# A change to a kernel

A Trainium2 kernel in Tile for eight cores. Each change is traced through the code before it is run; then its result is given, and at the end why.

## The inputs

From the reference program:

~~~python
D_MODEL = 2048
BATCH = 1
SEQ = 256
DEPTH = 1
D_MIX = D_MODEL
ATTN_HEADS = 8
HEAD_DIM = 128
D_ATTN = ATTN_HEADS * HEAD_DIM
SGU_GROUPS = 8
SGU_GROUP_DIM = (D_MIX - D_ATTN) // SGU_GROUPS
D_SGU = SGU_GROUPS * SGU_GROUP_DIM
D_IN = 3 * D_ATTN + 2 * D_SGU
MOBA_BLOCK = 256
MOBA_TOPK = 3
Q_CHUNK = 32
SGU_CHUNK = 128
D_FF = 5632
EPS = 1e-6
NEG_INF = -1e30
kernel_name = 'hymba_moba_sgu_macaron'
_drawn_inputs = setup_float32
def setup_float32(seed: int = 0) -> dict:
    key = jax.random.key(0)
    ks = jax.random.split(key, 20)
    n = lambda k, shape, s: jax.random.normal(k, shape, jnp.float32) * s
    gain = lambda k, shape: 1.0 + 0.05 * jax.random.normal(k, shape, jnp.float32)
    L = DEPTH
    return {
        'x': n(ks[0], (BATCH, SEQ, D_MODEL), 1.0),
        'ffn1_norm': gain(ks[1], (L, D_MODEL)),
        'ffn1_w_gate': n(ks[2], (L, D_MODEL, D_FF), D_MODEL ** -0.5),
        'ffn1_w_up': n(ks[3], (L, D_MODEL, D_FF), D_MODEL ** -0.5),
        'ffn1_w_down': n(ks[4], (L, D_FF, D_MODEL), D_FF ** -0.5),
        'mix_norm': gain(ks[5], (L, D_MODEL)),
        'w_in': n(ks[6], (L, D_MODEL, D_IN), D_MODEL ** -0.5),
        'q_norm': gain(ks[7], (L, HEAD_DIM)),
        'k_norm': gain(ks[8], (L, HEAD_DIM)),
        'sgu_ln_gain': gain(ks[9], (L, D_SGU)),
        'sgu_ln_bias': n(ks[10], (L, D_SGU), 0.02),
        'sgu_w_spatial': n(ks[11], (L, SGU_GROUPS, SGU_CHUNK, SGU_CHUNK), 0.5 * SGU_CHUNK ** -0.5),
        'sgu_b_spatial': 1.0 + 0.1 * jax.random.normal(ks[12], (L, SGU_GROUPS, SGU_CHUNK), jnp.float32),
        'attn_out_gain': gain(ks[13], (L, D_ATTN)),
        'sgu_out_gain': gain(ks[14], (L, D_SGU)),
        'w_out': n(ks[15], (L, D_MIX, D_MODEL), D_MIX ** -0.5),
        'ffn2_norm': gain(ks[16], (L, D_MODEL)),
        'ffn2_w_gate': n(ks[17], (L, D_MODEL, D_FF), D_MODEL ** -0.5),
        'ffn2_w_up': n(ks[18], (L, D_MODEL, D_FF), D_MODEL ** -0.5),
        'ffn2_w_down': n(ks[19], (L, D_FF, D_MODEL), D_FF ** -0.5),
    }
def setup_float32(seed=0):
    import zlib
    import numpy as np
    out = dict(_drawn_inputs(seed))
    spreads = {}
    factors = {'sgu_ln_gain': 7.062, 'sgu_ln_bias': 34.419, 'ffn2_norm': 3.972}
    for name, (base, spread) in spreads.items():
        noise = np.random.default_rng([zlib.crc32(name.encode()), seed]).standard_normal(out[name].shape)
        drawn = base * np.exp(spread * noise) if base else spread * noise
        out[name] = __import__('jax').numpy.asarray(drawn.astype(out[name].dtype))
    for name, factor in factors.items():
        out[name] = (out[name] * factor).astype(out[name].dtype)
    return out
def setup_inputs():
    return {k: jnp.asarray(v).astype(jnp.bfloat16) for k, v in setup_float32(0).items()}
~~~

## The kernel

This version passes the check below. Parts that the changes do not touch are left out, as marked.

~~~python
import contextlib
from concourse import bass, mybir
F32 = mybir.dt.float32
BF16 = mybir.dt.bfloat16
ACT = mybir.ActivationFunctionType
ALU = mybir.AluOpType
AX = mybir.AxisListType
SH = ("core_a", "core_b", "hbm")
EPS = 1e-6
NEG = -1e30
D = 2048
FS = 704
# ... lines 13 to 24 left out
def kernel(tc, ins, outs):
    nc = tc.nc
    out = outs[0]
    groups = [list(range(8))]
    v, s, g, t = nc.vector, nc.scalar, nc.gpsimd, nc.tensor
    with contextlib.ExitStack() as st:
        pool = st.enter_context(tc.sbuf_pool(name="const", bufs=1))
        wp = st.enter_context(tc.sbuf_pool(name="weights", bufs=1))
        work = st.enter_context(tc.sbuf_pool(name="work", bufs=2))
        sm = st.enter_context(tc.sbuf_pool(name="small", bufs=2))
        pb = st.enter_context(tc.psum_pool(name="pb", bufs=1))
        def bank(tag, shape=(128, 512)):
            return pb.tile(list(shape), F32, name=f"bk{tag}", tag=tag)
        ntb = [0]
        def tbank(tag=None):
            ntb[0] += 1
            return pb.tile([128, 4, 128], BF16, name="tb", tag=tag or ("T" if ntb[0] % 2 else "X"))
        E = mybir.EngineType
        st.enter_context(tc.manual_schedule(engines={E.PE, E.SP, E.Activation, E.DVE, E.Pool}))
        ident = pool.tile([128, 128], BF16, name="ident")
        v.memset(ident[:], 1.0)
        g.affine_select(out=ident[:], in_=ident[:], pattern=[[-1, 128]], compare_op=ALU.is_equal, fill=0.0, base=0, channel_multiplier=1)
        one = pool.tile([128, 512], BF16, name="one")
        v.memset(one[:], 1.0)
# ... lines 49 to 55 left out
        loads, hold = [], []
# ... lines 57 to 60 left out
        def ld(out_, in_, depth=DEPTH):
            d = nc.sync.dma_start(out=out_, in_=in_)
            while hold:
                data_dep(d, hold.pop())
            if len(loads) >= depth:
                data_dep(d, loads[-depth])
            loads.append(d)
        gu = [wp.tile([128, 2, FS], BF16, name=f"gu{k}") for k in range(16)]
        dn = [wp.tile([128, D], BF16, name=f"dn{k}") for k in range(6)]
        def load_gu(n, k):
            for j, u in enumerate(("gate", "up")):
                yield ld(gu[k][:, j], ins[f"{n}_w_{u}"][0, k * 128:(k + 1) * 128, :], 4 if n == "ffn2" and k < 3 else DEPTH)
        def load_dn(n, k, c):
            r = 128 if k < 5 else 64
            ld(dn[k][0:r, c * 1024:(c + 1) * 1024], ins[f"{n}_w_down"][0, k * 128:k * 128 + r, c * 1024:(c + 1) * 1024], 4)
        def load_ffn2():
            for k in range(16):
                yield from load_gu("ffn2", k)
            for c in range(2):
                for k in range(6):
                    yield load_dn("ffn2", k, c)
        ld(xs[0][0][:], xv[:, 0, 0])
        for k in range(16):
            list(load_gu("ffn1", k))
            if k in (1, 4, 8):
                for h in range(2):
                    ld(xs[h][(k + 2) // 3][:], xv[:, h, (k + 2) // 3])
        for k in range(6):
            for c in range(2):
                load_dn("ffn1", k, c)
        pid = nc.sync.partition_id()
        w1 = [wp.tile([128, 3, 4, 128], BF16, name=f"w1{k}") for k in range(4)]
        w2 = [wp.tile([128, 2, 4, 128], BF16, name=f"w2{k}") for k in range(4)]
        wiv = ins["w_in"][0].rearrange("(k p) (j c) -> p j k c", p=128, j=5)
        for k in range(4):
            for i, j in ((0, 0), (1, 1), (2, 4)):
                ld(w1[k][:, i], wiv[:, j, 4 * k:4 * k + 4, bass.ds(pid * 128, 128)], 4)
        for k in range(4):
            for i, j in ((0, 2), (1, 3)):
                ld(w2[k][:, i], wiv[:, j, 4 * k:4 * k + 4, bass.ds(pid * 128, 128)], 4)
        wo = [wp.tile([128, 4, 256], BF16, name=f"wo{i}") for i in range(4)]
        wov = ins["w_out"][0].rearrange("(k p) (j c) -> p j k c", p=128, j=2)
        def load_wo():
            for i in range(4):
                for j in range(2):
                    yield ld(wo[i][:, :, j * 128:(j + 1) * 128], wov[:, j, 4 * i:4 * i + 4, bass.ds(pid * 128, 128)], 4)
        aT = [[pool.tile([128, 2, 128], BF16, name=f"aT{h}{i}") for i in range(3)] for h in range(2)]
        for h in range(2):
            v.memset(aT[h][2][64:128, 1], 0.0)
        v.memset(dn[5][64:128, :], 0.0)
        mask = pool.tile([128, 256], BF16, name="mask")
        v.memset(mask[:], 0.0)
        g.affine_select(out=mask[:], in_=mask[:], pattern=[[-1, 256]], compare_op=ALU.is_ge, fill=NEG, base=128, channel_multiplier=1)
        dm = pool.tile([128, 1], F32, name="dm")
        def table(func, after):
            s.activation(out=dm[:], in_=after, func=func)
        table(ACT.Silu, mhalf[:, 0:1])
        pw = bank("X")
        for _ in range(8):
            t.matmul(pw[:], lhsT=one[:, 0:128], rhs=one[:], start=True, stop=True)
        c1 = pool.tile([128, 16], F32, name="c1")
        p = tbank()
        t.transpose(out=p[:, 0, 0:16], in_=vec1[:], identity=ident[0:16, 0:16])
        v.tensor_copy(out=c1[:], in_=p[:, 0, 0:16])
        xT = [[pool.tile([128, 4, 128], BF16, name=f"xT{h}{c}", tag=f"xT{h}{c}") for c in range(4)] for h in range(2)]
        def x_t(h, c):
            p = tbank()
            for i in range(4):
                t.transpose(out=p[:, i], in_=xs[h][c][:, i * 128:(i + 1) * 128], identity=ident[:])
            v.tensor_tensor(out=xT[h][c][:], in0=p[:], in1=c1[:, 4 * c:4 * c + 4].unsqueeze(2).broadcast_to([128, 4, 128]), op=ALU.mult)
        def rsq(out_, in_, eps=EPS):
            v.tensor_scalar(out=out_, in0=in_, scalar1=eps, scalar2=None, op0=ALU.add)
            g.tensor_tensor(out=out_, in0=out_, in1=mhalf[:, 0:out_.shape[1]], op=ALU.pow)
        rs = {}
        xms = [pool.tile([128, 4], F32, name=f"xms{h}") for h in range(2)]
        def x_sq(h, c):
            junk = work.tile([128, 512], BF16, name="junk")
            s.activation(out=junk[:], in_=xs[h][c][:], func=ACT.Square, scale=D ** -0.5, accum_out=xms[h][:, c:c + 1])
        def x_stat(h):
            ms = sm.tile([128, 1], F32, name="ms")
            v.tensor_reduce(out=ms[:], in_=xms[h][:], axis=AX.X, op=ALU.add)
            rs[h] = sm.tile([128, 1], F32, name="rs0")
# ... lines 143 to 152 stand in the diff
            nsem[0] += 1
            inc = cc.remote_dma_broadcast_einops(dst, src, remote_sem=sem, **kw)
            cc.wait_inc(sem, inc, acquire=[dst])
        def a2a(dst, src):
            xch(dst[:], src[:], rearrange="R p S f -> S p R f")
        def ag(dst, src):
            xch(dst[:], src[:], repeat="R p f -> S p R f")
        def take(it, n):
            last = None
            for _ in range(n):
                e = next(it, it)
                if e is it:
                    break
                last = e
            return last
        def gu_steps(h, lhs, banks):
            for k in range(16):
                for (c0, c1_), b in zip(CH, banks):
                    n = c1_ - c0
                    t.matmul(b[:, 0:2 * n], lhsT=lhs(k), rhs=gu[k][:, :, c0:c1_], start=(k == 0), stop=(k == 15))
                    yield
        def act_pre(h, banks, r):
            a = work.tile([128, FS], BF16, name="a")
            act = work.tile([128, FS], BF16, name="act")
            for (c0, c1_), b in zip(CH, banks):
                n = c1_ - c0
                s.activation(out=a[:, c0:c1_], in_=b[:, 0:n], func=ACT.Silu, scale=r[:])
                v.scalar_tensor_tensor(out=act[:, c0:c1_], in0=b[:, n:2 * n], scalar=r[:], in1=a[:, c0:c1_], op0=ALU.mult, op1=ALU.mult)
            return a, act
        def act_tr(h, act, tag=None):
            for i, (c0, c1_) in enumerate(CH):
                p = tbank(tag)
                t.transpose(out=p[:, 0], in_=act[:, c0:c0 + 128], identity=ident[:])
                m = c1_ - c0 - 128
                t.transpose(out=p[0:m, 1], in_=act[:, c0 + 128:c1_], identity=ident[:])
                if i == 0:
                    s.copy(out=aT[h][0][:], in_=p[:, 0:2])
                elif i == 1:
                    v.tensor_copy(out=aT[h][1][:], in_=p[:, 0:2])
                else:
# ... lines 193 to 238 stand in the diff
        kT = [pool.tile([128, 128], BF16, name=f"kT{h}") for h in range(2)]
        vv = [pool.tile([128, 2, 128], BF16, name=f"vv{h}") for h in range(2)]
# ... lines 241 to 247 stand in the diff
        CG = 0.044715
        KG = (2 / 3.141592653589793) ** 0.5
        class Mix:
            def __init__(self, h, bs, bg, bo):
                self.h, self.n = h, h + 1
                self.bs, self.bo, self.bg = bs, bo, bg
                self.snd = work.tile([128, 260], BF16, name="msnd")
                self.nst = sm.tile([128, 2], F32, name="mst")
                self.jk = work.tile([128, 128], BF16, name="jk")
            def stat(self):
                h = self.h
                self.r, ms = gathered_rs(ag1[h], "rsm")
                self.em = sm.tile([128, 2], F32, name="em")
                for i, e in enumerate((EPS, 4 * EPS)):
                    v.tensor_scalar(out=self.em[:, i:i + 1], in0=ms[:], scalar1=EPS, scalar2=e, op0=ALU.add, op1=ALU.mult)
                self.rg = sm.tile([128, 1], F32, name="rg")
                v.tensor_scalar(out=self.rg[:], in0=self.r[:], scalar1=CG * KG, scalar2=None, op0=ALU.mult)
            def mask(self):
                n = self.n
                self.ps = bank(self.bs, (128, 256))
                t.matmul(self.ps[:, 0:128 * n], lhsT=ident[:], rhs=mask[:, 256 - 128 * n:256], start=True, stop=False)
            def qk(self, p, pg):
                self.pg = pg
                fs = []
                for j, nm in ((1, "fk"), (0, "fqr")):
                    ms2 = sm.tile([128, 1], F32, name="m" + nm)
                    s.activation(out=self.jk[:], in_=p[:, j], func=ACT.Square, scale=128 ** -0.5, accum_out=ms2[:])
                    f = sm.tile([128, 1], F32, name=nm)
                    v.tensor_scalar(out=f[:], in0=ms2[:], scalar1=self.em[:, 0:1], scalar2=None, op0=ALU.add)
                    g.tensor_tensor(out=f[:], in0=f[:], in1=mhalf[:, 0:1], op=ALU.pow)
                    fs.append(f)
                self.q = work.tile([128, 128], BF16, name="q")
                self.k = work.tile([128, 128], BF16, name="k")
                s.copy(out=self.q[:], in_=p[:, 0])
                v.tensor_scalar(out=self.k[:], in0=p[:, 1], scalar1=fs[0][:], scalar2=None, op0=ALU.mult)
                self.fr = fs[1]
            def fqs(self):
                self.fq = sm.tile([128, 2], F32, name="fq")
                for i, e in enumerate((128 ** -0.5, -(128 ** -0.5))):
                    v.tensor_scalar(out=self.fq[:, i:i + 1], in0=self.fr[:], scalar1=e, scalar2=None, op0=ALU.mult)
            def tq(self):
                self.pq = tbank("T")
                t.transpose(out=self.pq[:, 0], in_=self.q[:], identity=ident[:])
                self.qT = work.tile([128, 128], BF16, name="qT")
                v.tensor_scalar(out=self.qT[:], in0=self.pq[:, 0], scalar1=gqk[:], scalar2=None, op0=ALU.mult)
            def tk(self):
                pk = tbank("X")
                t.transpose(out=pk[:, 0], in_=self.k[:], identity=ident[:])
                s.copy(out=kT[self.h][:], in_=pk[:, 0])
            def score(self):
                n, ps = self.n, self.ps
                for j in range(n):
                    t.matmul(ps[:, j * 128:(j + 1) * 128], lhsT=self.qT[:], rhs=kT[j][:], start=False, stop=(j == n - 1))
            def smax(self):
                n, ps = self.n, self.ps
                mx = sm.tile([128, 1], F32, name="mx")
                v.tensor_reduce(out=mx[:], in_=ps[:, 0:128 * n], axis=AX.X, op=ALU.max)
                self.nm = sm.tile([128, 1], F32, name="nm")
                v.tensor_tensor(out=self.nm[:], in0=mx[:], in1=self.fq[:, 1:2], op=ALU.mult)
            def sexp(self):
                n, ps = self.n, self.ps
                self.pe = work.tile([128, 256], BF16, name="pe")
                self.sx = sm.tile([128, 1], F32, name="sumx")
                s.activation(out=self.pe[:, 0:128 * n], in_=ps[:, 0:128 * n], func=ACT.Exp, scale=self.fq[:, 0:1], bias=self.nm[:], accum_out=self.sx[:])
            def norm(self):
                n, sx = self.n, self.sx
                ri = sm.tile([128, 1], F32, name="ri")
                v.reciprocal(out=ri[:], in_=sx[:])
                v.tensor_scalar(out=self.pe[:, 0:128 * n], in0=self.pe[:, 0:128 * n], scalar1=ri[:], scalar2=None, op0=ALU.mult)
            def tp(self):
                n = self.n
                pp = tbank("T")
                for j in range(n):
                    t.transpose(out=pp[:, j], in_=self.pe[:, j * 128:(j + 1) * 128], identity=ident[:])
                self.pT = work.tile([128, 2, 128], BF16, name="pT")
                v.tensor_copy(out=self.pT[:, 0:n], in_=pp[:, 0:n])
            def gelu(self, p, nm, lin=None):
                z = work.tile([128, 128], F32, name=nm)
                s.activation(out=z[:], in_=p, func=ACT.Square, scale=self.r[:])
                yield z
                v.scalar_tensor_tensor(out=z[:], in0=z[:], scalar=1 / CG, in1=p, op0=ALU.add, op1=ALU.mult)
                yield z
                s.activation(out=z[:], in_=z[:], func=ACT.Tanh, scale=self.rg[:])
                yield z
                v.scalar_tensor_tensor(out=z[:], in0=z[:], scalar=1.0, in1=p if lin is None else lin, op0=ALU.add, op1=ALU.mult)
                yield z
            def gate1(self, n):
                if n:
                    if not hasattr(self, "zg"):
                        self.zg = self.gelu(self.pg[:, 0], "zg")
                    self.z = take(self.zg, n)
            def u1(self, n):
                if not hasattr(self, "zu"):
                    self.zu = self.gelu(self.p2[:, 1], "zu", vv[self.h][:, 1])
                self.uz = take(self.zu, n)
            def gate2(self):
                z = self.z
                bs = sm.tile([128, 6], F32, name="bs")
                v.bn_stats(out=bs[:], in_=z[:])
                self.mv = sm.tile([128, 2], F32, name="mv")
                v.bn_aggr(out=self.mv[:], in_=bs[:])
                self.rl = sm.tile([128, 1], F32, name="rl")
                v.tensor_tensor(out=self.rl[:], in0=self.mv[:, 1:2], in1=self.em[:, 1:2], op=ALU.add)
                g.tensor_tensor(out=self.rl[:], in0=self.rl[:], in1=mhalf[:, 0:1], op=ALU.pow)
            def gate3(self):
                t1 = work.tile([128, 128], F32, name="t1")
                v.scalar_tensor_tensor(out=t1[:], in0=self.z[:], scalar=self.mv[:, 0:1], in1=lng[:, 0], op0=ALU.subtract, op1=ALU.mult)
                self.t1 = t1
            def gate4(self):
                self.gn = work.tile([128, 128], BF16, name="gn")
                v.tensor_scalar(out=self.gn[:], in0=self.t1[:], scalar1=self.rl[:], scalar2=None, op0=ALU.mult)
            def spatial(self):
                pm = bank(self.bg, (128, 128))
                t.matmul(pm[:], lhsT=wsT[:], rhs=lng[:, 1], start=True, stop=False)
                t.matmul(pm[:], lhsT=wsT[:], rhs=self.gn[:], start=False, stop=True)
                self.pm = pm
            def val(self):
                s.activation(out=vv[self.h][:], in_=self.p2[:], func=ACT.Copy, scale=self.r[:])
            def u(self):
                self.sg = work.tile([128, 128], BF16, name="sg")
                v.scalar_tensor_tensor(out=self.sg[:], in0=self.pm[:], scalar=hb[:], in1=self.uz[:], op0=ALU.add, op1=ALU.mult)
            def pv(self):
                n = self.n
                pt, pf = bank(self.bo[0], (128, 128)), bank(self.bo[1], (128, 128))
                for j in range(n):
                    t.matmul(pt[:], lhsT=self.pT[:, j], rhs=vv[j][:, 0], start=(j == 0), stop=(j == n - 1))
                for j in range(n):
                    t.matmul(pf[:], lhsT=vv[j][:, 0], rhs=self.pT[:, j], start=(j == 0), stop=(j == n - 1))
                s.activation(out=self.jk[:], in_=pt[:], func=ACT.Square, scale=1 / 32.0, accum_out=self.nst[:, 0:1])
                v.tensor_scalar(out=self.snd[:, 0:128], in0=pf[:], scalar1=c2[:, 6:7], scalar2=None, op0=ALU.mult)
            def fin1(self):
                self.pgt = tbank("X")
                t.transpose(out=self.pgt[:, 0], in_=self.sg[:], identity=ident[:])
                s.activation(out=self.jk[:], in_=self.sg[:], func=ACT.Square, scale=1 / 32.0, accum_out=self.nst[:, 1:2])
            def fin2(self):
                snd, pg = self.snd, self.pgt
                v.tensor_scalar(out=snd[:, 128:256], in0=pg[:, 0], scalar1=c2[:, 7:8], scalar2=None, op0=ALU.mult)
                v.tensor_copy(out=snd[:, 256:258], in_=self.nst[:])
                d = v.tensor_tensor(out=snd[:, 258:260], in0=self.nst[:], in1=snd[:, 256:258], op=ALU.subtract)
# ... lines 387 to 424 stand in the diff
            for k in range(6):
                t.matmul(b[:], lhsT=aT[h][k // 2][:, k % 2], rhs=rhs[0](dn[k]), start=(k == 0), stop=(k == 5))
                yield b
        def down_n(h, rhs):
            return take(down_g(h, rhs), 6)
        def warm(n, tag="X"):
            b = bank(tag)
            for _ in range(n):
                t.matmul(b[:], lhsT=one[:, 0:128], rhs=one[:], start=True, stop=True)
        bA = [bank(f"A{i}") for i in range(3)]
        bB = [bank(f"B{i}") for i in range(3)]
        sA = gu_steps(0, lambda k: xT[0][k // 4][:, k % 4], bA)
        sB = gu_steps(1, lambda k: xT[1][k // 4][:, k % 4], bB)
        x_t(0, 0)
        x_t(1, 0)
        for k in range(16):
            if k in (3, 7, 11):
                for h in range(2):
                    x_t(h, k // 4 + 1)
            take(sA, 3)
            if k in (1, 5, 9, 13):
                x_sq(0, k // 4)
                x_sq(1, k // 4)
            if k == 13:
                x_stat(0)
                x_stat(1)
            take(sB, 1 + k % 2)
        vec2 = pool.tile([9, 128], BF16, name="vec2")
        gpid = g.partition_id()
        for i, nm in enumerate(("mix_norm", "ffn2_norm")):
            g.dma_start(out=vec2[2 * i:2 * i + 2], in_=ins[nm][0].rearrange("(j c) -> j c", j=2)[:, bass.ds(gpid * 128, 128)])
        for i, nm in enumerate(("q_norm", "k_norm", "attn_out_gain", "sgu_out_gain")):
            g.dma_start(out=vec2[4 + i:5 + i], in_=ins[nm][0:1, :])
        g.dma_start(out=vec2[8:9], in_=ins["sgu_b_spatial"][0, 0:1, :])
        lng = pool.tile([128, 2, 128], BF16, name="lng")
        g.dma_start(out=lng[:, 0], in_=ins["sgu_ln_gain"][0:1, :].broadcast_to([128, 128]))
        g.dma_start(out=lng[:, 1], in_=ins["sgu_ln_bias"][0:1, :].broadcast_to([128, 128]))
        wsp = pool.tile([128, 128], BF16, name="wsp")
        g.dma_start(out=wsp[:], in_=ins["sgu_w_spatial"][0, 0])
        xo = pool.tile([128, 2, 256], BF16, name="xo")
        for j in range(2):
            g.dma_start(out=xo[:, :, j * 128:(j + 1) * 128],
                        in_=ins["x"][0].rearrange("(h p) (j c) -> p h j c", p=128, j=2)[:, :, j, bass.ds(gpid * 128, 128)])
        a, act = act_pre(0, bA, rs[0])
# ... lines 469 to 476 stand in the diff
                t.matmul(dA[n][:], lhsT=aT[0][k // 2][:, k % 2], rhs=dn[k][:, n * 512:(n + 1) * 512], start=(k == 0), stop=(k == 5))
            if k == 4:
                c2 = pool.tile([128, 9], F32, name="c2")
                p = tbank("T")
                t.transpose(out=p[:, 0, 0:9], in_=vec2[:], identity=ident[0:9, 0:9])
                v.tensor_copy(out=c2[:], in_=p[:, 0, 0:9])
                g.affine_select(out=wsp[:], in_=wsp[:], pattern=[[-1, 128]], compare_op=ALU.is_ge, fill=0.0, base=0, channel_multiplier=1)
                wsT = pool.tile([128, 128], BF16, name="wsT")
                t.transpose(out=p[:, 1], in_=wsp[:], identity=ident[:])
                v.tensor_scalar(out=wsT[:], in0=p[:, 1], scalar1=0.5, scalar2=None, op0=ALU.mult)
                gqk = pool.tile([128, 1], F32, name="gqk")
                v.tensor_tensor(out=gqk[:], in0=c2[:, 4:5], in1=c2[:, 5:6], op=ALU.mult)
                hb = pool.tile([128, 1], F32, name="hb")
                v.tensor_scalar(out=hb[:], in0=c2[:, 8:9], scalar1=0.5, scalar2=None, op0=ALU.mult)
                gm = pool.tile([128, 2], F32, name="gm")
# ... lines 492 to 535 stand in the diff
        mA.gate2()
        mA.p2, = take(w, 16)
        mA.gate3()
# ... lines 539 to 589 stand in the diff
        mB.u1(2)
        mB.val()
        take(sA, 9)
        mB.gate3()
        mB.norm()
        mB.u1(1)
        mB.gate4()
        mB.tp()
        mB.u1(1)
        mB.spatial()
        take(sA, 2)
        mB.u()
        mB.pv()
        take(sA, 3)
# ... lines 604 to 616 stand in the diff
        rB, _ = gathered_rs(ag2[1], "rs2")
        bB = [bank(f"B{i}") for i in range(3)]
        sB = gu_steps(1, l2(1), bB)
        take(sB, 6)
        for _ in range(3):
            take(aA, 1)
            take(sB, 2)
        ov = out[0].rearrange("(h p) (j r f) -> h j p r f", h=2, j=2, r=8)
        def rs_send(i, ys):
            xch(rs2[i][:], ys[:], rearrange="R p S f -> S p R f")
        def fin_sum(i, tag):
            b = bank(tag, (128, 128))
            for r in range(8):
# ... lines 630 to 651 stand in the diff
        aB = act_tr(1, act, "T")
        d = down_g(0, (cols1(3), "X"))
        take(d, 5)
        take(aB, 1)
        b = take(d, 1)
        fin_sum(0, "A0")
        take(aB, 1)
# ... lines 659 to 669 stand in the diff
        for q, tg in ((0, "A1"), (1, "X")):
            b = bank(tg, (128, 256))
            for k in range(6):
                t.matmul(b[:], lhsT=aT[1][k // 2][:, k % 2], rhs=dn[k][:, 1536 + q * 256:1792 + q * 256], start=(k == 0), stop=(k == 5))
            o = ys[:, 4 + 2 * q:6 + 2 * q]
            i = b[:].rearrange("p (r f) -> p r f", r=2)
            (v.tensor_copy if q else s.copy)(out=o, in_=i)
        rs_send(3, ys)
        fin_sum(3, "B0")
~~~

## The check

Each version is built for the chip and then run in the instruction-level simulator with its race detector on. The run must end, and the outputs must be finite and agree with the reference within bounds. A version can fail by a data race, a semaphore race, a deadlock, NaN or inf, wrong values, a read of memory that it has not written, or a refusal by the build. The simulator fills memory that was never written with NaN and refuses most reads of bytes that still belong to an earlier tile. Tile gives a tile its slot at its first write; tiles of one tag take their slots in the order in which the code first writes them, while other ready work may be reordered; a deadlock over slots is found when the kernel is built. The race detector takes semaphore waits and drains, with what follows from them, as order. Queue order serves between TensorE's matmuls and transposes, except in the row-tile case below; on another engine it does not order a compute instruction's write after an earlier compute instruction's read, whatever the distance. It also counts as data races, when nothing orders them, two engines on one PSUM bank and 32-partition quadrant, reads included; two matmuls from different row tiles of one tiling mode into one bank and quadrant; and two Pool instructions in which different Q7 cores both read or both write the same 16 partitions, the cores being counted from each operand's start partition. A wait on an engine's compute instruction covers its earlier compute instructions. Most reads of SBUF or PSUM bytes last written under another tensor's name are refused, padding included.

## Change 1, to the kernel above

~~~diff
--- before.py
+++ after.py
@@ -143,10 +143,13 @@
             rsq(rs[h][:], ms[:])
         def xt(name, shape):
             return [pool.tile(shape, BF16, name=f"{name}{h}") for h in range(2)]
-        rs1, ag1, agm, ag2 = xt("rs1", [128, 8, 256]), xt("ag1", [128, 8, 258]), xt("agm", [128, 8, 260]), xt("ag2", [128, 8, 258])
+        def xt2(name, shapes):
+            return [[pool.tile([128, 8, n], BF16, name=f"{name}{h}{j}") for j, n in enumerate(shapes)] for h in range(2)]
+        agm = xt("agm", [128, 8, 260])
+        rs1, ag1, ag2 = xt2("rs1", (128, 128)), xt2("ag1", (128, 130)), xt2("ag2", (128, 132))
         rs2, agf = ([pool.tile([128, 8, 128], BF16, name=f"{nm}{i}") for i in range(4)] for nm in ("rs2", "agf"))
-        bufs = [b for l in (rs1, ag1, agm, ag2, rs2, agf) for b in l]
-        cc = st.enter_context(tc.collective(replica_groups=groups, shared_outs=[b[:] for b in bufs], sems=16))
+        bufs = [b for l in (*rs1, *ag1, agm, *ag2, rs2, agf) for b in l]
+        cc = st.enter_context(tc.collective(replica_groups=groups, shared_outs=[b[:] for b in bufs], sems=22))
         nsem = [0]
         def xch(dst, src, **kw):
             sem = cc.sems[nsem[0]]
@@ -193,46 +196,62 @@
                     s.copy(out=aT[h][2][:, 0], in_=p[:, 0])
                     s.copy(out=aT[h][2][0:64, 1], in_=p[0:64, 1])
                 yield
-        def ys_out(ys, n, b):
-            o = ys[:, 4 * (n % 2):4 * (n % 2) + 4, (n // 2) * 128:(n // 2) * 128 + 128]
+        def piece(j):
+            return work.tile([128, 8, 128], BF16, name="ys", tag=f"ys{j}")
+        def put(ys, n, b, eng):
+            o = ys[:, 4 * (n % 2):4 * (n % 2) + 4]
             i = b[:].rearrange("p (r f) -> p r f", r=4)
-            if n % 2:
-                return s.copy(out=o, in_=i)
-            return v.tensor_copy(out=o, in_=i)
+            return (s.copy if eng else v.tensor_copy)(out=o, in_=i)
         def put_stat(dst, stat):
-            v.tensor_copy(out=dst[:, 0:1], in_=stat)
-            return v.tensor_tensor(out=dst[:, 1:2], in0=stat, in1=dst[:, 0:1], op=ALU.subtract)
+            n = stat.shape[1]
+            v.tensor_copy(out=dst[:, 0:n], in_=stat)
+            return v.tensor_tensor(out=dst[:, n:2 * n], in0=stat, in1=dst[:, 0:n], op=ALU.subtract)
         def gathered_rs(buf, n):
             ms = sm.tile([128, 1], F32, name="gms")
-            v.tensor_reduce(out=ms[:], in_=buf[:, :, 256:258], axis=AX.XY, op=ALU.add)
+            v.tensor_reduce(out=ms[:], in_=buf[1][:, :, 128:], axis=AX.XY, op=ALU.add)
             r = sm.tile([128, 1], F32, name=n)
             rsq(r[:], ms[:])
             return r, ms
         x1 = {}
-        def x1_sum(h, tags):
-            sq = [work.tile([128, 128], BF16, name=f"sq{j}") for j in range(2)]
-            snd = work.tile([128, 258], BF16, name="snd1")
-            for j in range(2):
-                b = bank(tags[j], (128, 128))
-                for r in range(8):
-                    t.matmul(b[:], lhsT=rs1[h][:, r, j * 128:(j + 1) * 128], rhs=ident[:], start=(r == 0), stop=False)
-                t.matmul(b[:], lhsT=xo2[:, h, j * 128:(j + 1) * 128], rhs=ident[:], start=False, stop=True)
-                s.activation(out=sq[j][:], in_=b[:], func=ACT.Square, scale=0.5 * D ** -0.5)
-                v.tensor_scalar(out=snd[:, j * 128:(j + 1) * 128], in0=b[:], scalar1=gm[:, j:j + 1], scalar2=None, op0=ALU.mult)
-                yield sq, snd
-        def x1_send(h, tag, sq, snd):
+        x1s = {}
+        def x1_sum(h, j, tag):
+            sq = work.tile([128, 128], BF16, name=f"sq{j}")
+            snd = work.tile([128, 128 + 2 * j], BF16, name=f"snd1{j}")
+            b = bank(tag, (128, 128))
+            for r in range(8):
+                t.matmul(b[:], lhsT=rs1[h][j][:, r], rhs=ident[:], start=(r == 0), stop=False)
+            t.matmul(b[:], lhsT=xo2[:, h, j * 128:(j + 1) * 128], rhs=ident[:], start=False, stop=True)
+            def send():
+                d = v.tensor_scalar(out=snd[:, 0:128], in0=b[:], scalar1=gm[:, j:j + 1], scalar2=None, op0=ALU.mult)
+                if j == 0:
+                    ag(ag1[h][0], snd)
+                return d
+            def square():
+                s.activation(out=sq[:], in_=b[:], func=ACT.Square, scale=0.5 * D ** -0.5)
+            if j == 0:
+                d = send()
+                square()
+            else:
+                square()
+                d = send()
+            x1s[h, j] = sq, snd
+            return d
+        def x1_send(h, tag):
             b = bank(tag, (128, 1))
             for j in range(2):
-                t.matmul(b[:], lhsT=sq[j][:], rhs=one[:, 0:1], start=(j == 0), stop=(j == 1))
-            d = put_stat(snd[:, 256:258], b[:])
-            ag(ag1[h], snd)
+                t.matmul(b[:], lhsT=x1s[h, j][0][:], rhs=one[:, 0:1], start=(j == 0), stop=(j == 1))
+            snd = x1s[h, 1][1]
+            d = put_stat(snd[:, 128:130], b[:])
+            ag(ag1[h][1], snd)
             return d
         def x1_keep(h, tag):
             b = bank(tag, (128, 256))
-            for r in range(8):
-                t.matmul(b[:], lhsT=ident[:], rhs=rs1[h][:, r], start=(r == 0), stop=False)
-                yield
-            t.matmul(b[:], lhsT=ident[:], rhs=xo2[:, h], start=False, stop=True)
+            for j in range(2):
+                c = slice(j * 128, (j + 1) * 128)
+                for r in range(8):
+                    t.matmul(b[:, c], lhsT=ident[:], rhs=rs1[h][j][:, r], start=(r == 0), stop=False)
+                    yield
+                t.matmul(b[:, c], lhsT=ident[:], rhs=xo2[:, h, c], start=False, stop=True)
             x1[h] = pool.tile([128, 256], F32, name=f"x1{h}", tag=f"xT{h}0")
             s.activation(out=x1[h][:], in_=b[:], func=ACT.Copy, scale=0.5)
             yield
@@ -241,7 +260,7 @@
         def w_in(h, w, parts):
             ps = [bank(tag, (128, n, 128)) for _, n, tag in parts]
             for k in range(16):
-                l = ag1[h][:, k % 8, (k // 8) * 128:(k // 8) * 128 + 128]
+                l = ag1[h][k // 8][:, k % 8, 0:128]
                 for p, (j, n, _) in zip(ps, parts):
                     t.matmul(p[:], lhsT=l, rhs=w[k // 4][:, j:j + n, k % 4], start=(k == 0), stop=(k == 15))
                 yield ps
@@ -387,38 +406,42 @@
                 ag(agm[self.h], snd)
                 return d
         x2 = {}
-        def w_out(h, tag):
+        def w_stat(h):
             ms = sm.tile([128, 2], F32, name="wms")
             v.tensor_reduce(out=ms[:], in_=agm[h][:, :, 256:260].rearrange("p r (l a) -> p a r l", a=2), axis=AX.XY, op=ALU.add)
             r2 = sm.tile([128, 2], F32, name="wr")
             rsq(r2[:], ms[:])
-            pa, ps = bank(tag[0], (128, 256)), bank(tag[1], (128, 256))
-            for a, p in enumerate((pa, ps)):
+            return r2, sm.tile([128, 2], F32, name="nst")
+        def w_out(h, j, tags, st):
+            c = slice(j * 128, (j + 1) * 128)
+            r2, nst = st
+            x2b = work.tile([128, 128], BF16, name=f"x2b{j}")
+            tmp = work.tile([128, 128], F32, name=f"wtmp{j}")
+            for a in range(2):
+                p = bank(tags[a], (128, 128))
                 for r in range(8):
                     k = a * 8 + r
-                    t.matmul(p[:], lhsT=agm[h][:, r, a * 128:(a + 1) * 128], rhs=wo[k // 4][:, k % 4], start=(r == 0), stop=(r == 7))
-                    if k == 7:
-                        tmp = work.tile([128, 256], F32, name="wtmp")
-                        v.scalar_tensor_tensor(out=tmp[:], in0=pa[:], scalar=r2[:, 0:1], in1=x1[h][:], op0=ALU.mult, op1=ALU.add)
+                    t.matmul(p[:], lhsT=agm[h][:, r, a * 128:(a + 1) * 128], rhs=wo[k // 4][:, k % 4, c], start=(r == 0), stop=(r == 7))
+                    if r < 7:
+                        yield
+                v.scalar_tensor_tensor(out=(x2b if a else tmp)[:], in0=p[:], scalar=r2[:, a:a + 1], in1=tmp[:] if a else x1[h][:, c], op0=ALU.mult, op1=ALU.add)
+                if a == 0:
                     yield
-            x2b = work.tile([128, 256], BF16, name="x2b")
-            v.scalar_tensor_tensor(out=x2b[:], in0=ps[:], scalar=r2[:, 1:2], in1=tmp[:], op0=ALU.mult, op1=ALU.add)
-            nst = sm.tile([128, 1], F32, name="nst")
-            j2 = work.tile([128, 256], BF16, name="j2", tag="junk")
-            s.activation(out=j2[:], in_=x2b[:], func=ACT.Square, scale=D ** -0.5, accum_out=nst[:])
-            yield x2b, nst, tmp, ps, r2
-        def x2_keep(h, x2b, nst, tmp, ps, r2):
-            x2[h] = pool.tile([128, 256], F32, name=f"x2{h}", tag=f"xT{h}1")
-            v.scalar_tensor_tensor(out=x2[h][:], in0=ps[:], scalar=r2[:, 1:2], in1=tmp[:], op0=ALU.mult, op1=ALU.add)
-        def x2_send(h, x2b, nst, tmp, ps, r2):
-            snd = work.tile([128, 258], BF16, name="snd")
+            j2 = work.tile([128, 128], BF16, name="j2", tag="junk")
+            s.activation(out=j2[:], in_=x2b[:], func=ACT.Square, scale=D ** -0.5, accum_out=nst[:, j:j + 1])
+            yield x2b, tmp, p
+        def x2_keep(h, j, st, w):
+            if j == 0:
+                x2[h] = [pool.tile([128, 128], F32, name=f"x2{h}{i}", tag=f"xT{h}{1 + i}") for i in range(2)]
+            v.scalar_tensor_tensor(out=x2[h][j][:], in0=w[2][:], scalar=st[0][:, 1:2], in1=w[1][:], op0=ALU.mult, op1=ALU.add)
+        def x2_send(h, j, st, w):
+            snd = work.tile([128, 128 + 4 * j], BF16, name=f"snd2{j}")
             pn = tbank("T")
-            for j in range(2):
-                t.transpose(out=pn[:, j], in_=x2b[:, j * 128:(j + 1) * 128], identity=ident[:])
-            v.tensor_tensor(out=snd[:, 0:256].rearrange("p (j f) -> p j f", j=2), in0=pn[:, 0:2],
-                            in1=c2[:, 2:4].unsqueeze(2).broadcast_to([128, 2, 128]), op=ALU.mult)
-            d = put_stat(snd[:, 256:258], nst[:])
-            ag(ag2[h], snd)
+            t.transpose(out=pn[:, 0], in_=w[0][:], identity=ident[:])
+            d = v.tensor_scalar(out=snd[:, 0:128], in0=pn[:, 0], scalar1=c2[:, 2 + j:3 + j], scalar2=None, op0=ALU.mult)
+            if j:
+                d = put_stat(snd[:, 128:132], st[1][:])
+            ag(ag2[h][j], snd)
             return d
         def down_g(h, rhs):
             b = bank(rhs[1])
@@ -469,8 +492,6 @@
         take(sB, 4)
         for _ in act_tr(0, act):
             take(sB, 1)
-        ysA = work.tile([128, 8, 256], BF16, name="ys", tag="ys")
-        ysB = work.tile([128, 8, 256], BF16, name="ys", tag="ys")
         dA = [bank(tg) for tg in ("A0", "A1", "A2", "X")]
         for k in range(6):
             for n in range(4):
@@ -492,44 +513,51 @@
                 v.tensor_scalar(out=gm[:], in0=c2[:, 0:2], scalar1=0.5, scalar2=None, op0=ALU.mult)
                 xo2 = pool.tile([128, 2, 256], BF16, name="xo2")
                 v.tensor_scalar(out=xo2[:], in0=xo[:], scalar1=2.0, scalar2=None, op0=ALU.mult)
-            take(sB, 1 if k < 5 else 48)
-        for n in range(4):
-            ys_out(ysA, n, dA[n])
-        a2a(rs1[0], ysA)
+            if k < 5:
+                take(sB, 1)
+        for j in range(2):
+            ys = piece(j)
+            put(ys, 2 * j, dA[2 * j], 0)
+            put(ys, 2 * j + 1, dA[2 * j + 1], 1)
+            a2a(rs1[0][j], ys)
+        take(sB, 7)
+        x1_sum(0, 0, "A0")
+        take(sB, 48)
         a, act = act_pre(1, bB, rs[1])
-        sq, snd = take(x1_sum(0, ("A0", "A1")), 2)
+        x1_sum(0, 1, "A1")
         aB = act_tr(1, act)
         take(aB, 1)
-        x1_send(0, "A0", sq, snd)
+        x1_send(0, "A2")
         take(aB, 3)
         table(ACT.Exp, a[:, FS - 1:FS])
         def cols1(n):
             return lambda w: w[:, n * 512:(n + 1) * 512]
         mA, mB = Mix(0, "A0", "A1", ("A0", "A2")), Mix(1, "B0", "B1", ("B0", "B2"))
-        ys_out(ysB, 0, down_n(1, (cols1(0), "B0")))
-        d1 = down_g(1, (cols1(1), "B1"))
-        take(d1, 3)
+        ysB = [piece(j) for j in range(2)]
+        put(ysB[0], 0, down_n(1, (cols1(0), "B0")), 0)
+        put(ysB[0], 1, down_n(1, (cols1(1), "B1")), 1)
+        a2a(rs1[1][0], ysB[0])
+        put(ysB[1], 2, down_n(1, (cols1(2), "B2")), 0)
         mA.stat()
         pqk, pg = take(w_in(0, w1, ((0, 2, "A0"), (2, 1, "A1"))), 16)
         mA.qk(pqk, pg)
         mA.gate1(2)
-        ys_out(ysB, 1, take(d1, 3))
-        ys_out(ysB, 2, down_n(1, (cols1(2), "B2")))
+        x1_sum(1, 0, "B1")
         w = w_in(0, w2, ((0, 2, "A2"),))
+        d3 = down_g(1, (cols1(3), "B0"))
+        take(d3, 3)
         mA.tk()
         mA.tq()
         mA.fqs()
         mA.mask()
         mA.gate1(1)
-        d3 = down_g(1, (cols1(3), "B0"))
-        take(d3, 3)
+        b3 = take(d3, 3)
         mA.score()
         mA.smax()
-        b3 = take(d3, 3)
         lw = load_wo()
         take(lw, 2)
-        hold.append(ys_out(ysB, 3, b3))
-        a2a(rs1[1], ysB)
+        hold.append(put(ysB[1], 3, b3, 1))
+        a2a(rs1[1][1], ysB[1])
         take(lw, 5)
         mA.sexp()
         mA.gate1(1)
@@ -539,51 +567,54 @@
         mA.norm()
         mA.u1(1)
         mA.gate4()
+        x1_sum(1, 1, "X")
         mA.tp()
         mA.u1(1)
         mA.val()
         mA.spatial()
-        xs1 = x1_sum(1, ("B1", "B2"))
+        hold.append(x1_send(1, "X"))
+        mB.stat()
+        wi = w_in(1, w1, ((0, 2, "B0"), (2, 1, "B1")))
+        wj = w_in(1, w2, ((0, 2, "B2"),))
+        take(wi, 6)
         mA.u1(2)
-        take(xs1, 1)
         mA.u()
         mA.pv()
-        sq, snd = take(xs1, 1)
+        take(wi, 2)
+        take(wj, 2)
         mA.fin1()
-        hold.append(x1_send(1, "B0", sq, snd))
         hold.append(mA.fin2())
-        list(x1_keep(0, "X"))
-        list(x1_keep(1, "T"))
+        take(wj, 6)
         take(lw, 1)
         lf = load_ffn2()
         take(lf, 6)
-        mB.stat()
-        wi = w_in(1, w1, ((0, 2, "B0"), (2, 1, "B1")))
-        take(wi, 8)
-        wA = take(w_out(0, ("A1", "A2")), 17)
-        take(wi, 4)
-        hold.append(x2_send(0, *wA))
-        take(lf, 19)
-        x2_keep(0, *wA)
-        def l2(h):
-            return lambda k: ag2[h][:, k % 8, (k // 8) * 128:(k // 8) * 128 + 128]
-        rA, _ = gathered_rs(ag2[0], "rs2")
-        bA = [bank(f"A{i}") for i in range(3)]
-        sA = gu_steps(0, l2(0), bA)
-        pqk, pg = take(wi, 4)
+        pqk, pg = take(wi, 8)
         mB.qk(pqk, pg)
+        list(x1_keep(0, "X"))
+        st = w_stat(0)
+        wa = take(w_out(0, 0, ("A0", "A1"), st), 16)
+        wb = w_out(0, 1, ("A2", "X"), st)
+        take(wb, 8)
+        hold.append(x2_send(0, 0, st, wa))
+        wb = take(wb, 8)
+        x2_keep(0, 0, st, wa)
         mB.gate1(2)
-        w = w_in(1, w2, ((0, 2, "B2"),))
-        take(w, 10)
         mB.tk()
         mB.tq()
+        hold.append(x2_send(0, 1, st, wb))
+        x2_keep(0, 1, st, wb)
+        take(lf, 19)
         mB.fqs()
         mB.mask()
         mB.gate1(1)
-        take(w, 2)
+        mB.p2, = take(wj, 8)
         mB.score()
         mB.smax()
-        mB.p2, = take(w, 4)
+        list(x1_keep(1, "T"))
+        def l2(h):
+            return lambda k: ag2[h][k // 8][:, k % 8, 0:128]
+        bA = [bank(f"A{i}") for i in range(3)]
+        sA = gu_steps(0, l2(0), bA)
         mB.sexp()
         mB.gate1(1)
         mB.gate2()
@@ -604,13 +635,20 @@
         mB.fin1()
         hold.append(mB.fin2())
         take(lf, 7)
+        rA, _ = gathered_rs(ag2[0], "rs2")
         table(ACT.Silu, mB.pe[:, 0:1])
         take(sA, 12)
-        wB = take(w_out(1, ("B0", "B1")), 17)
+        st = w_stat(1)
+        wa = take(w_out(1, 0, ("B0", "B1"), st), 16)
+        wb = w_out(1, 1, ("B2", "X"), st)
+        take(wb, 8)
+        hold.append(x2_send(1, 0, st, wa))
+        wb = take(wb, 8)
+        x2_keep(1, 0, st, wa)
         take(sA, 4)
-        hold.append(x2_send(1, *wB))
+        hold.append(x2_send(1, 1, st, wb))
+        x2_keep(1, 1, st, wb)
         take(lf, 99)
-        x2_keep(1, *wB)
         take(sA, 48)
         a, act = act_pre(0, bA, rA)
         aA = act_tr(0, act, "T")
@@ -630,22 +668,16 @@
                 t.matmul(b[:], lhsT=ident[:], rhs=rs2[i][:, r], start=(r == 0), stop=(r == 7))
             x3 = work.tile([128, 128], BF16, name="x3")
             h, j = i // 2, i % 2
-            v.scalar_tensor_tensor(out=x3[:], in0=b[:], scalar=0.5, in1=x2[h][:, j * 128:(j + 1) * 128], op0=ALU.mult, op1=ALU.add)
+            v.scalar_tensor_tensor(out=x3[:], in0=b[:], scalar=0.5, in1=x2[h][j][:], op0=ALU.mult, op1=ALU.add)
             xch(agf[i][:], x3[:], repeat="R p f -> S p R f")
             nc.sync.dma_start(out=ov[h, j], in_=agf[i][:])
-        def piece():
-            return work.tile([128, 8, 128], BF16, name="ysp", tag="ys")
-        def put(ys, n, b, eng):
-            o = ys[:, 4 * (n % 2):4 * (n % 2) + 4]
-            i = b[:].rearrange("p (r f) -> p r f", r=4)
-            (s.copy if eng else v.tensor_copy)(out=o, in_=i)
         take(sB, 12)
-        ys = piece()
+        ys = piece(0)
         put(ys, 0, down_n(0, (cols1(0), "A0")), 0)
         put(ys, 1, down_n(0, (cols1(1), "A1")), 1)
         rs_send(0, ys)
         take(sB, 12)
-        ys1 = piece()
+        ys1 = piece(1)
         put(ys1, 2, down_n(0, (cols1(2), "A2")), 0)
         take(sB, 48)
         a, act = act_pre(1, bB, rB)
@@ -659,11 +691,11 @@
         put(ys1, 3, b, 0)
         rs_send(1, ys1)
         take(aB, 2)
-        ys = piece()
+        ys = piece(0)
         put(ys, 0, down_n(1, (cols1(0), "B0")), 0)
         put(ys, 1, down_n(1, (cols1(1), "B1")), 1)
         rs_send(2, ys)
-        ys = piece()
+        ys = piece(1)
         fin_sum(1, "A0")
         put(ys, 2, down_n(1, (cols1(2), "B2")), 0)
         fin_sum(2, "A2")
~~~

### Trace

1. The hunks in order.
 - rs1, ag1 and ag2 become two tiles per half, `rs1[h][j]`, `ag1[h][j]`, `ag2[h][j]` (128, 128/130, 128/132 columns). `sems` goes from 16 to 22.
 - `ys_out` becomes `piece`/`put` on tags ys0 and ys1. `put_stat` takes n columns. `gathered_rs` reads `buf[1][:, :, 128:]`. `x1_sum` takes one column half and one bank. `x1_keep` has two matmul groups in one bank.
 - `w_in` indexes `ag1[h][k // 8]`.
 - `w_out` splits into `w_stat` and a per-half generator on two banks. `x2_keep` and `x2_send` are per half. x2 uses slots xT{h}1 and xT{h}2.
 - The ysA/ysB tiles are removed.
 - The mixer section is reordered, with banks A0 to A2, B0 to B2, X and T.
 - The h=1 tail uses B0, B1, B2, X.
 - `fin_sum` reads `x2[h][j]`; `piece(0)` and `piece(1)` serve the ffn2 sends.

2. Semaphores. `xch` takes `cc.sems[nsem[0]]` and increments the index. The calls are rs1 4, ag1 4, agm 2, ag2 4, rs2 4 and agf 4, which makes 22. The index ends at 21, so `sems=22` fits, with one semaphore per exchange.

3. Is the split layout the same? Formerly block n went to rows 4*(n%2).. and column block n//2. Now `put(ys, 2 * j, dA[2 * j], 0)` puts n=0,1 in piece 0 and n=2,3 in piece 1 with the same rows. For k=0, `w_in` reads `ag1[h][0][:, 0, 0:128]`; for k=9 it reads `ag1[h][1][:, 1, 0:128]`; for k=15, `[1][:, 7]`. These match (k//8, k%8).

4. Is everything sent written first? In `x1_sum` with j=0, snd is 128 wide and fully written by the tensor_scalar before `ag`. With j=1 it is 130 wide: `send()` writes 0:128 and `put_stat(snd[:, 128:130], ...)` the rest, before `ag(ag1[h][1], snd)`. In `x2_send` with j=1 the width is 132 and `put_stat` with n=2 writes 128:130 and 130:132. nst's two columns come from the two Square accumulations, j=0 and j=1, both before `x2_send(…, 1, …)`. `gathered_rs` then sums 2 or 4 columns over 8 cores, giving the full statistic.

5. Does the second `start=True` in `x1_keep` spoil the first half? Group j=0 ends with its xo2 matmul before j=1 begins. By the Trainium skill's PSUM page, first_mm clears bits over the bank and leaves data, so the finished columns 0:128 stay. It closes.

6. Generator counts. `w_out`: a=0 yields at r=0..6 (7) and after its vector op (8); a=1 yields 7 more and the tuple (16). `take(..., 16)` and 8+8 both return the tuple `(x2b, tmp, p)`, where p is the bank of a=1. wi takes 6+2+8 = 16; wj takes 2+6+8 = 16; lw takes 2+5+1 = 8. All end as needed.

7. PSUM slots in the early part, one slot per tag (`pb` has `bufs=1`).
 - `x1_sum(0, 0, "A0")` follows both puts that read A0 and A1; `x1_send(0, "A2")` follows the put of dA[2].
 - `x1_sum(1, 0, "B1")` follows `put(ysB[0], 1, ...)`.
 - d3 on B0 follows put 0. wi on B0 is first written by `take(wi, 6)`, after `put(ysB[1], 3, b3, 1)`. wj on B2 follows put 2.
 - `x1_sum(1, 1, "X")` follows `mA.tk`'s `s.copy`; `x1_send(1, "X")` follows the square and scale of that tile; `mA.fin1` then takes X, and `fin2` reads it before `x1_keep(0, "X")`.
 Each next writer comes after the earlier tile's last reader in code.

8. PSUM slots in the x2 part for h=0. `wa` uses A0 and A1; its last bank is A1, read by `x2_keep(0, 0, st, wa)`, and the next writer of A1 is `sA`, later. `wb` is `w_out(0, 1, ("A2", "X"), st)`: for a=1, `p = bank(tags[a], ...)` is on tag X. Its readers are the vector op making x2b1 and `x2_keep(0, 1, st, wb)`, through `in0=w[2][:]`.

9. Does anything write X between those two readers? After the second `take(wb, 8)` the order is `x2_keep(0, 0, st, wa)`, `mB.gate1(2)`, `mB.tk()`, `mB.tq()`, `hold.append(x2_send(0, 1, st, wb))`, `x2_keep(0, 1, st, wb)`. `tk` does `pk = tbank("X")` and writes it with `t.transpose(out=pk[:, 0], ...)`. So pk needs X while wb's p still has a reader to come, in `x2_keep(0, 1, ...)`. A tile's slot is released only after all its accessors.

10. Can the late reader run first and free X? `manual_schedule(engines={E.PE, E.SP, E.Activation, E.DVE, E.Pool})` covers both engines, taken here as code order on each.
 - PE: pk transpose (waits for X), then `mB.tq`'s `t.transpose(out=self.pq[:, 0], ...)`, then `x2_send(0, 1)`'s transpose.
 - DVE: `mB.tq`'s `v.tensor_scalar(out=self.qT[:], in0=self.pq[:, 0], ...)`, then `x2_send(0, 1)`'s tensor_scalar and `put_stat`, then `x2_keep(0, 1)`.
 The DVE qT instruction waits for pq, which PE writes after pk. PE's pk waits for `x2_keep(0, 1)`, which stands behind qT on DVE. With the code order of `manual_schedule` on PE and DVE, neither side can pass. The cycle is closed: pk → x2_keep(0, 1) → qT → pq → pk.

11. Is there another escape? A second X slot would be one, but `bufs=1`. Only a scheduler free to lift `x2_keep(0, 1)` above qT would avoid the cycle: its inputs p, tmp, r2 and the slot xT02 are ready by then. The manual schedule for DVE speaks against that. `x2_send(0, 0)` uses T before `tq`, and its reader comes at once, so T adds nothing.

12. Remaining places. For h=1, `w_out(1, 1, ("B2", "X"), st)` is followed by `take(sA, 4)`, `x2_send(1, 1)` on T and `x2_keep(1, 1)`, with no X writer between. x2 tiles (512 bytes) fit the xT slots (1024 bytes), whose old readers were the ffn1 matmuls. ys0 and ys1 have two slots each, reused in code order. Two-engine reads of one bank, such as send and square in `x1_sum`, are on one tensor and Tile serialises them.

13. Weighing. Counts, layouts, statistics and initialised bytes all close. The one fault is the slot cycle on X: `mB.tk` wants the bank before `x2_keep(0, 1, st, wb)` has read it, and that read stands on DVE behind work that needs PE past `tk`. It holds on every run when queues keep code order, and it is met at the build, before any value is computed. The forecast is a deadlock over the slot of tag X.

Verdict before the run: it deadlocks (chance of passing: 6 in 100).

### Result

The version deadlocked.

~~~text
concourse.bass_interp.DeadlockException: Deadlock detected!
Tile tb_1024 (needed by I-1025, InstMatmult from kernel.py::314) is waiting for a slot of tag 'X' of pool 'pb' (bufs=1); all of that tag's slots are held by bkX_1006.
If the tiles on a line above must be live at the same time, raise bufs= for their tag or give some of them another tag.
Core 0, ins I-1026, InstTensorCopy from kernel.py::315 deadlocked waiting for instruction I-1025, InstMatmult from kernel.py::314 to complete in instruction I-1026
Core 0, ins I-1028, InstMatmult from kernel.py::309 deadlocked waiting for instruction I-1025, InstMatmult from kernel.py::314 to start in instruction I-1028
Core 0, ins I-1030, InstTensorScalarPtr from kernel.py::311 deadlocked waiting for instruction I-1028, InstMatmult from kernel.py::309 to complete in instruction I-1030
Core 0, ins I-1033, InstMatmult from kernel.py::440 deadlocked waiting for instruction I-1028, InstMatmult from kernel.py::309 to start in instruction I-1033
Core 0, ins I-1034, InstTensorScalarPtr from kernel.py::441 deadlocked waiting for instruction I-1033, InstMatmult from kernel.py::440 to complete in instruction I-1034
Core 0, ins I-1034, InstTensorScalarPtr from kernel.py::441 deadlocked waiting for instruction I-1028, InstMatmult from kernel.py::309 to start in instruction I-1034
Core 0, ins I-1034, InstTensorScalarPtr from kernel.py::441 deadlocked waiting for instruction I-1030, InstTensorScalarPtr from kernel.py::311 to start in instruction I-1034
Core 0, ins I-1035, InstTensorCopy from kernel.py::207 deadlocked waiting for instruction I-1034, InstTensorScalarPtr from kernel.py::441 to start in instruction I-1035
Core 0, ins I-1036, InstTensorTensor from kernel.py::208 deadlocked waiting for instruction I-1035, InstTensorCopy from kernel.py::207 to complete in instruction I-1036
Core 0, ins I-1037, InstRemoteDMABroadcastHostgenTriggerAnt from kernels/tile
~~~

## Trying a fix

Steps 9 and 10 found this fault. bkX_1006 is the X bank of w_out(0, 1, ("A2", "X"), st); tb_1024 is pk in mB.tk, written by I-1025. I-1028 to I-1034 are the tq and x2_send links ahead of x2_keep(0, 1, st, wb), which must move above mB.tk().

~~~diff
--- before.py
+++ after.py
@@ -599,9 +599,9 @@
         wb = take(wb, 8)
         x2_keep(0, 0, st, wa)
+        x2_keep(0, 1, st, wb)
         mB.gate1(2)
         mB.tk()
         mB.tq()
         hold.append(x2_send(0, 1, st, wb))
-        x2_keep(0, 1, st, wb)
         take(lf, 19)
         mB.fqs()
~~~

x2_keep(0, 1, st, wb) then needs only the finished X bank, tmp and r2, and x2[0] already exists from the j=0 call. The last reader of X precedes pk on every queue, so the cycle is gone. x2_send(0, 1) reads only x2b and nst. In the h=1 part no X writer stands between the bank and its late reader. The remaining risk is a second fault in the reordered mixer or a left-out line, such as a race that the deadlock hid. Chance of passing: 82 in 100.

The patched version passed the check.

The run confirms that the moved read ends the deadlock and no second fault follows; it was not run on a chip. The fault is cured; `x2_send(0, 1, st, wb)` gives up its place before the keep. "Must move" is too strong: another tag for `pk` would do. "Needs only" omits slot xT02, and "reads only x2b and nst" omits `ident` and `c2`. "On every queue" is wrong: DVE reads, PE writes `pk`.

## Why change 1 failed

The deciding rule is that a slot is freed only after all its tile's accessors, while `manual_schedule` keeps each engine in code order. It comes from the trace and agrees with the message and the run.

Before the change the late read of `x2_keep` was of a bank on tag A2. The next A2 tile in code, in `bA`, came after `x2_keep(0, *wA)`, so `mB.tk()` could take X freely.

On a chip. The build stops while the instructions are being ordered, so no program exists and nothing reaches a chip.

The trace in hindsight. Steps 8 to 10 decided it, and they hold: the late reader, the X writer in `tk`, and the PE and DVE orders. The printed chain also passes through I-1033, the transpose of `x2_send(0, 1)`, which step 10 lists but leaves out of its closed cycle. The counts hold when redone: 22 exchanges for 22 semaphores, 16 yields of `w_out`, and 16 each for wi and wj. Step 2's "The index ends at 21" is wrong: 21 is the last index used, and `nsem[0] += 1` leaves it at 22. The "Only" in step 11 is too strong: lifting the transposes of `tq` and `x2_send(0, 1)` above that of `pk` on PE would also have avoided the cycle.

Steps 10 and 11 took code order on the scheduled engines from `manual_schedule`, as an assumption. The result agrees with it, since `x2_keep(0, 1, st, wb)` was not lifted above the q scaling. Steps 7 and 12 rested partly on left-out code, and the pass of the patched version bears them out.

To carry over. When a change moves an accumulator to a PSUM tag with one slot, find its last reader, including a late second use, and see whether another tile of that tag is first written before that reader in code order. If one is, check that the reader does not wait, through its inputs or its engine's order, for that write or for work queued behind it; if it does, the slot is never freed.
